# A change to a kernel

A Trainium2 kernel in raw Bass. Each change is traced through the code before it is run; then its result is given, and at the end why.

## The inputs

From the reference program:

~~~python
D_MODEL = 1024
BATCH = 1
SEQ = 1024
DEPTH = 1
HEAD_DIM = 64
FOX_HEADS = 8
DIL_GROUPS = ((128, 1), (512, 4), (2048, 16))
DIL_HEADS_PER_GROUP = 4
N_DIL_GROUPS = len(DIL_GROUPS)
DIL_HEADS = N_DIL_GROUPS * DIL_HEADS_PER_GROUP
QK_HEADS = FOX_HEADS + DIL_HEADS
FOX_WIDTH = FOX_HEADS * HEAD_DIM
DIL_WIDTH = DIL_HEADS * HEAD_DIM
DIL_OUT_WIDTH = DIL_HEADS_PER_GROUP * HEAD_DIM
Q_BLOCK = 128
NUM_BUCKETS = 32
REL_MAX_DISTANCE = 2048
N_GROUPS = 4
EXPERTS_PER_GROUP = 8
N_EXPERTS = N_GROUPS * EXPERTS_PER_GROUP
TOP_K_IN_GROUP = 2
EXPERT_HIDDEN = D_MODEL // 2
MOE_BLOCK = 128
EPS = 1e-6
OFF_FOX_Q = 0
OFF_FOX_K = OFF_FOX_Q + FOX_WIDTH
OFF_FOX_V = OFF_FOX_K + FOX_WIDTH
OFF_FOX_F = OFF_FOX_V + FOX_WIDTH
OFF_DIL_Q = OFF_FOX_F + FOX_HEADS
OFF_DIL_K = OFF_DIL_Q + DIL_WIDTH
OFF_DIL_V = OFF_DIL_K + DIL_WIDTH
OFF_GATE_A = OFF_DIL_V + DIL_WIDTH
OFF_GATE_B = OFF_GATE_A + D_MODEL
N_IN = OFF_GATE_B + D_MODEL
kernel_name = 'hybrid_fox_dilated_hmoe_adaln'
def setup_inputs(seed: int = 0) -> dict:
    key = jax.random.key(seed)
    ks = jax.random.split(key, 21)
    def nrm(k, shape, scale):
        return jax.random.normal(k, shape, jnp.float32) * scale
    return {
        'x': nrm(ks[0], (BATCH, SEQ, D_MODEL), 1.0),
        'c': nrm(ks[1], (BATCH, D_MODEL), 1.0),
        'rel_bias_table': nrm(ks[2], (NUM_BUCKETS, DIL_HEADS), 0.5),
        'w_ada': nrm(ks[3], (DEPTH, D_MODEL, 6 * D_MODEL), D_MODEL ** -0.5),
        'b_ada': nrm(ks[4], (DEPTH, 6 * D_MODEL), 0.02),
        'norm1_g': 1.0 + nrm(ks[5], (DEPTH, D_MODEL), 0.02),
        'w_in': nrm(ks[6], (DEPTH, D_MODEL, N_IN), D_MODEL ** -0.5),
        'b_forget': 3.0 + nrm(ks[7], (DEPTH, FOX_HEADS), 0.1),
        'q_gain': 1.0 + nrm(ks[8], (DEPTH, QK_HEADS, HEAD_DIM), 0.02),
        'k_gain': 1.0 + nrm(ks[9], (DEPTH, QK_HEADS, HEAD_DIM), 0.02),
        'w_branch_a': nrm(ks[10], (DEPTH, FOX_WIDTH, D_MODEL), FOX_WIDTH ** -0.5),
        'w_branch_b': nrm(ks[11], (DEPTH, DIL_OUT_WIDTH, D_MODEL), DIL_OUT_WIDTH ** -0.5),
        'w_out': nrm(ks[12], (DEPTH, D_MODEL, D_MODEL), D_MODEL ** -0.5),
        'norm2_g': 1.0 + nrm(ks[13], (DEPTH, D_MODEL), 0.02),
        'w_router_group': nrm(ks[14], (DEPTH, D_MODEL, N_GROUPS), D_MODEL ** -0.5),
        'b_router_group': nrm(ks[15], (DEPTH, N_GROUPS), 0.01),
        'w_router_expert': nrm(ks[16], (DEPTH, D_MODEL, N_EXPERTS), D_MODEL ** -0.5),
        'b_router_expert': nrm(ks[17], (DEPTH, N_EXPERTS), 0.01),
        'w1': nrm(ks[18], (DEPTH, N_EXPERTS, D_MODEL, EXPERT_HIDDEN), D_MODEL ** -0.5),
        'w3': nrm(ks[19], (DEPTH, N_EXPERTS, D_MODEL, EXPERT_HIDDEN), D_MODEL ** -0.5),
        'w2': nrm(ks[20], (DEPTH, N_EXPERTS, EXPERT_HIDDEN, D_MODEL), EXPERT_HIDDEN ** -0.5),
    }
def setup_inputs(seed=0):
    import zlib
    import numpy as np
    out = dict(_drawn_inputs(seed))
    spreads = {}
    factors = {'norm1_g': 3.046,
     'q_gain': 5.198,
     'k_gain': 4.619,
     'b_router_group': 62.49,
     'b_router_expert': 16.047,
     'norm2_g': 4.147}
    for name, (base, spread) in spreads.items():
        noise = np.random.default_rng([zlib.crc32(name.encode()), seed]).standard_normal(out[name].shape)
        drawn = base * np.exp(spread * noise) if base else spread * noise
        out[name] = __import__('jax').numpy.asarray(drawn.astype(out[name].dtype))
    for name, factor in factors.items():
        out[name] = (out[name] * factor).astype(out[name].dtype)
    return out
~~~

## The kernel

This version passes the check below. Parts that the changes do not touch are left out, as marked.

~~~python
from contextlib import ExitStack
import concourse.bass as bass
from concourse import mybir
from concourse.alu_op_type import AluOpType as ALU
ACT = mybir.ActivationFunctionType
AX = mybir.AxisListType
F32 = mybir.dt.float32
F32R = mybir.dt.float32r
BF16 = mybir.dt.bfloat16
I32 = mybir.dt.int32
U32 = mybir.dt.uint32
P = 128
T = 1024
D = 1024
KT = D // P
NT = T // P
HALF = 512
E = 64
FOX_HEADS, DIL_HEADS, NG = 8, 12, 3
DILATION = (1, 4, 16)
ORDER_STEP = (1, 4, 8)
# ... lines 22 to 26 left out
OFF_GB = OFF_GA + D
N_GROUPS, PER_GROUP = 4, 8
N_EXP = N_GROUPS * PER_GROUP
HID = D // 2
N_ROUTE = N_GROUPS + N_EXP
SLOTS = 128
MAX_BLK = 48
N_OVER = MAX_BLK - N_EXP
# ... lines 35 to 41 stand in the diff
R_PRI4, R_PRI8, R_I32, R_I16, R_BID = 0, 4, 12, 44, 60
K_COLS = K_ROW + R_BID + MAX_BLK
def build(nc, x, c, rel, w_ada, b_ada, n1, w_in, b_f, qg, kg, w_a, w_b, w_out, n2, w_rg, b_rg,
          w_re, b_re, w1, w3, w2, cst, oh, out):
    KB = 1024
    BASE = 16512
    RP, RA, RH, RB, RY, RW, RS, RK = (BASE + v * KB for v in (0, 15, 47, 111, 143, 167, 193, 201))
    ctx = ExitStack()
    with ctx:
        def at(name, shape, dt, offset):
            return nc.alloc_sbuf_tensor_at(name, shape, dt, offset=offset)
        def sems(text):
            return [ctx.enter_context(nc.semaphore(name)) for name in text.split()]
        def dram(name, shape, dt=F32):
# ... lines 56 to 61 left out
        consts = keep("consts", K_COLS)
        ones = keep("ones", P)
        ident = consts[:, K_ID:K_ID + P]
# ... lines 65 to 78 left out
        id_bf = keep("id_bf", P, BF16)
        cm_bf = keep("cm_bf", P, BF16)
# ... lines 81 to 84 left out
        rstd = keep("rstd", NT)
# ... lines 86 to 90 left out
        tab = keep("tab", DIL_HEADS)
# ... lines 92 to 99 left out
        rows = at("rows", [P, P], F32, RB)
        ohs = at("ohs", [P, NG * 384], F32, RB + 512)
        relrow = at("relrow", [4, NG, 384], F32, RB + 6 * KB)
        ada_w = [at(f"ada_w{i}", [P, KT, 256], F32, RW + i * 8 * KB) for i in range(4)]
        ada_row = at("ada_row", [1, 2 * D], F32, RB + 24 * KB)
        ADA_FIRST, ADA_CHUNKS = 2 * D // 256, 6 * D // 256
# ... lines 106 to 151 left out
        g_tmp = [at(f"g_tmp{i}", [P, 2, HALF], F32, RA + 24 * KB + i * 4096) for i in range(2)]
        m_hi = at("m_hi", [P, KT, T], F32R, RH)
        m_lo = at("m_lo", [P, KT, T], F32R, RH + 32 * KB)
        x2 = at("x2", [P, NT, D], F32, RA)
        OC = 256
        o_raw = [at(f"o_raw{i}", [P, KT, OC], F32, RY + i * 8192) for i in range(3)]
        o_hi = [at(f"o_hi{i}", [P, KT, OC], F32R, RW + i * 16384) for i in range(2)]
# ... lines 159 to 165 stand in the diff
        CHUNKS = 12
        e_raw = [at(f"e_raw{i}", [P, 2, HID], F32, RW + i * 4096) for i in range(CHUNKS // 2)]
        e_hi = [at(f"e_hi{i}", [P, 2, HID], F32R, RH + i * 8192) for i in range(CHUNKS)]
        e_lo = [at(f"e_lo{i}", [P, 2, HID], F32R, RH + i * 8192 + 4096) for i in range(CHUNKS)]
        y_e = at("y_e", [P, D], F32, RY)
        gate_act = at("gate_act", [P, HID], F32, RY + 8 * KB)
        act_in = at("act_in", [P, HID], F32, RY + 10 * KB)
        xg = at("xg", [P, D], F32, RY + 12 * KB)
        xT_hi = at("xT_hi", [P, KT, P], F32R, RY + 16 * KB)
# ... lines 175 to 180 left out
        def scratch(name, shape, dt=F32, where=0):
# ... lines 182 to 195 left out
        before = at("before", [P, NT, N_EXP], F32, RY + 19 * KB + 512)
# ... lines 197 to 200 left out
        assert free[1] + 640 <= RW
        exp_cmp = at("exp_cmp", [1, N_OVER, N_EXP], F32, RY + 17 * KB + 512)
        exp_of = at("exp_of", [1, N_OVER], F32, RY + 20 * KB + 512)
        bank = ctx.enter_context(nc.psum_tensor("bank", [P, 8, HALF], F32))
        d_rel = dram("d_rel", [DIL_HEADS, P, 384])
        d_cum = dram("d_cum", [FOX_HEADS * NT, P])
        d_rec = dram("d_rec", [NG, T, 4 * UW])
        d_mod = dram("d_mod", [48, P])
# ... lines 209 to 217 stand in the diff
        rstd_ok, xn_ok, xT_pe, xT_act, h_hi_ok, h_lo_ok = sems(
            "rstd_ok xn_ok xT_pe xT_act h_hi_ok h_lo_ok")
        w_ld = sems("w_ld_a w_ld_b")
        w_hi_ok, w_lo_ok, v_pe, v_ev_act, v_ev_dve = sems(
            "w_hi_ok w_lo_ok v_pe v_ev_act v_ev_dve")
        proj_pe, sq_ok, ss_pe, ln_ok, rs_ok, norm_ok = sems("proj_pe sq_ok ss_pe ln_ok rs_ok norm_ok")
        qkT_hi_ok, qkT_lo_ok = sems("qkT_hi_ok qkT_lo_ok")
        qk_pe, min_ok, exp_ok, turn_pe, pT_act, pT_dve, pv_pe, rden_ok, y_ok, yT_pe, yT_ok = sems(
            "qk_pe min_ok exp_ok turn_pe pT_act pT_dve pv_pe rden_ok y_ok yT_pe yT_ok")
        rec_st = sems("rec_st0 rec_st1")
        fg_ok, fg_act, cum_pe, cum_dve, cumT_pe, cumT_ev, cum_st, cum_ld = sems(
            "fg_ok fg_act cum_pe cum_dve cumT_pe cumT_ev cum_st cum_ld")
        mrec_ld, mrg_d, mrg_e, mrg_y, mrg_pe, mrg_ev = sems("mrec_ld mrg_d mrg_e mrg_y mrg_pe mrg_ev")
        mod_st, gate_ld, y_hi_ok, y_lo_ok = sems("mod_st gate_ld y_hi_ok y_lo_ok")
        ada_ev, adaT_pe, bg_pe, bg_row_ok = sems("ada_ev adaT_pe bg_pe bg_row_ok")
        bg_ld = sems("bg_ld0 bg_ld1")
        g_ld = sems("g_ld0 g_ld1 g_ld2")
        g_hi_ok, g_lo_ok, gate_pe, gate_e, merged_ok = sems("g_hi_ok g_lo_ok gate_pe gate_e merged_ok")
# ... lines 236 to 242 stand in the diff
            "e_hi_ok e_lo_ok e_used xg_ld xgT_pe xT_hi_ok xT_lo_ok")
        idx_ok, ye_end = sems("idx_ok ye_end")
        slot_y = sems(" ".join(f"slot_y{t}" for t in range(NT // 2)))
        sig_e, silu_v, act_ok, actT_pe, aT_hi_ok, aT_lo_ok, ye_act, ye_dve, ye_st = sems(
            "sig_e silu_v act_ok actT_pe aT_hi_ok aT_lo_ok ye_act ye_dve ye_st")
        f_act, f_dve, f_pool, out_st = sems("f_act f_dve f_pool out_st")
# ... lines 249 to 253 left out
            nc.scalar.wait_ge(chain_a, links["a"])
        def link_v(ins):
# ... lines 256 to 261 stand in the diff
            for p in range(2):
                jobs.append(("qk", OFF_DQ + (2 * g + p) * P, OFF_DK + (2 * g + p) * P))
# ... lines 264 to 269 left out
        assert sum(bg_of.values()) == ADA_CHUNKS - ADA_FIRST
# ... lines 271 to 287 left out
        def dve_ada_bg(dve, j):
            for i, n in enumerate(bg_chunks(j)):
                dve.wait_ge(bg_pe, n - ADA_FIRST + 1)
                row = bg_row[n % 4][:, :]
                if n - ADA_FIRST >= 4:
                    dve.wait_ge(mod_st, 16 * (n - ADA_FIRST - 3))
# ... lines 294 to 315 left out
        def act_split(act, j):
            for i, (raw, hi, _) in enumerate(split_parts(j)):
                act.wait_ge(w_ld[i], 16 * (j + 1))
                if j:
                    products_done(act, j - 1)
                nc.scalar.activation(hi, raw, ACT.Copy).then_inc(w_hi_ok, 1)
        def dve_split(dve, j):
            for i, (raw, hi, lo) in enumerate(split_parts(j)):
                dve.wait_ge(w_hi_ok, 2 * j + i + 1)
                nc.vector.tensor_tensor(lo, raw, hi.bitcast(F32), ALU.subtract).then_inc(w_lo_ok, 1)
# ... lines 326 to 511 left out
        def act_pair(act, jp, j):
# ... lines 513 to 521 left out
            def root(n):
# ... lines 523 to 526 left out
                nc.scalar.activation(rs_head[:, :], bank[:, 7, :], ACT.Ln, scale=1.0 / E,
                                     bias=eps_col[:, :]).then_inc(ln_ok, 1)
# ... lines 529 to 557 left out
            def split(n):
# ... lines 559 to 561 left out
                src, dst = normed[n % 2][:, :], placed(qkT_hi[i][:, :], g, half)
                if g > 0:
                    src = src.rearrange("p (n r) -> p n r", r=ORDER_STEP[g])
# ... lines 565 to 595 left out
        def dve_pair(dve, jp, j):
# ... lines 597 to 606 left out
            def split(n):
                i, half = n % 2, n // 2
                src = normed[n % 2][:, :]
                hi, lo = (placed(t[i][:, :], g, half) for t in (qkT_hi, fox_lo if g < 0 else dil_lo))
                if g > 0:
                    src = src.rearrange("p (n r) -> p n r", r=ORDER_STEP[g])
                dve.wait_ge(qkT_hi_ok, 4 * jp + n + 1)
                nc.vector.tensor_tensor(lo, src, hi.bitcast(F32), ALU.subtract).then_inc(qkT_lo_ok, 1)
            def minimum(u):
# ... lines 616 to 632 left out
                nc.vector.tensor_tensor_reduce(out=logits[u % 2][:, 0:kw], in0=s_at(u, kw), in1=add,
                                               scale=1.0, scalar=3e38, op0=ALU.add, op1=ALU.min,
# ... lines 635 to 647 left out
            def result(u):
                q, a, _, _ = units[u]
                src = bank[:, (4, 7)[u % 2], 0:E]
# ... lines 651 to 778 left out
        def act_sig(e, first=False):
# ... lines 780 to 784 left out
            A.activation(gate_act[:, :], gate_act[:, :], ACT.Ln, bias=ones[:, 0:1]).then_inc(sig_e, 1)
            A.wait_ge(sig_e, 3 * e + 2)
            A.activation(gate_act[:, :], gate_act[:, :], ACT.Exp, scale=-1.0).then_inc(sig_e, 1)
        def dve_silu(e):
            V.wait_ge(sig_e, 3 * e + 3)
            V.tensor_tensor(gate_act[:, :], gate_act[:, :], bank[:, 0, :], ALU.mult).then_inc(silu_v, 1)
        def dve_act(e, first=False):
# ... lines 792 to 795 left out
            V.tensor_tensor(act_in[:, :], gate_act[:, :], bank[:, 1, :], ALU.mult).then_inc(act_ok, 1)
# ... lines 797 to 809 left out
        def dve_y(b, place=8):
# ... lines 811 to 813 left out
            V.tensor_copy(y_e[:, HALF:D], bank[:, 3, :]).then_inc(ye_dve, 1)
# ... lines 815 to 878 left out
        def sp_up(sp, step, expert):
            for i in range(8):
                src = (w1_v, w3_v)[i // 4][bass.ds(expert * 8 + 2 * (i % 4), 2), :, :]
                chunk_load(sp, step, i, src.rearrange("k p n -> p k n"))
        def sp_down(sp, step, expert, place=8):
            for i in range(4):
                c = slice(i // 2 * HID, (i // 2 + 1) * HID)
                src = w2_v[bass.ds(expert * 4 + 2 * (i % 2), 2), :, c]
# ... lines 887 to 892 left out
        def pool_gather(pool):
            pool.indirect_dma_start(xg[:, :], None, d_h2, bass.IndirectOffsetOnAxis(ap=idx_now[:, :], axis=0)).then_inc(xg_ld, 16)
        def bc(ap, axis, shape):
            return ap.unsqueeze(axis).to_broadcast([P] + shape)
        def pick(dst, scores, top, priority, groups):
            link_v(V.tensor_reduce(top[:, :], scores, AX.X, ALU.max))
            link_v(V.tensor_tensor(dst[:, :, :], scores, bc(top[:, :], 2, [NT, groups]), ALU.is_equal))
            link_v(V.tensor_tensor(dst[:, :, :], dst[:, :, :], bc(priority, 1, [NT, groups]), ALU.mult))
            link_v(V.tensor_reduce(e_first[:, :], dst[:, :, :], AX.X, ALU.max))
            link_v(V.tensor_tensor(dst[:, :, :], dst[:, :, :], bc(e_first[:, :], 2, [NT, groups]), ALU.is_equal))
        def dve_route():
            row = lambda at, n: consts[:, K_ROW + at:K_ROW + at + n]
            G, EG = N_GROUPS, PER_GROUP
            V.wait_ge(rt_pe, 1)
            link_v(V.tensor_tensor(lg[:, :, :], bank[:, 4, 0:NT * N_ROUTE].rearrange("p (t n) -> p t n", t=NT),
                                   bc(brr[:, :], 1, [NT, N_ROUTE]), ALU.add))
            gl = lg[:, :, 0:G]
            el = lg[:, :, G:].rearrange("p t (g e) -> p t g e", g=G)
# ... lines 911 to 913 left out
            link_v(V.tensor_tensor(pr, el, bc(g_hot[:, :, :], 3, [NT, G, EG]), ALU.mult))
            link_v(V.tensor_reduce(e_in[:, :, :], r_prod[:, :, :].rearrange("p t (g e) -> p t e g", g=G), AX.X, ALU.add))
            pick(hot1, e_in[:, :, :], m_one, row(R_PRI8, EG), EG)
            link_v(V.tensor_scalar(e_next[:, :, :], hot1[:, :, :], -3e38, None, ALU.mult))
# ... lines 918 to 945 left out
            src, dst = 1, 2
            for s in (1, 2, 4, 8, 16):
                V.tensor_copy(over[dst][:, 0:s], over[src][:, 0:s])
                link_v(V.tensor_tensor(over[dst][:, s:], over[src][:, s:], over[src][:, 0:N_EXP - s], ALU.add))
                src, dst = dst, src
# ... lines 951 to 972 left out
            link_v(V.scalar_tensor_tensor(out=rank[:, :, :], in0=rank[:, :, :], scalar=float(MAX_BLK), in1=r_blk[:, :, :],
                                          op0=ALU.mult, op1=ALU.add))
            for k, hot in enumerate((hot1, hot2)):
                for g in range(G):
                    last = V.tensor_tensor(r_mask[:, :, g * EG:(g + 1) * EG], hot[:, :, :],
                                           bc(g_hot[:, :, g], 2, [NT, EG]), ALU.mult)
                link_v(last)
                for value, to in ((rank, sidx_f), (r_prod, dest_f)):
                    link_v(V.tensor_tensor(r_blk[:, :, :], r_mask[:, :, :], value[:, :, :], ALU.mult))
# ... lines 982 to 987 stand in the diff
            A.activation(h2T[:, f, half * HALF:(half + 1) * HALF], bank[:, n % 4, :],
                         ACT.Copy).then_inc(h2_act, 1)
        V = nc.vector
        A = nc.scalar
        def merge_dve(half):
            V.wait_ge(mrec_ld, 48 * (half + 1))
            nm = [mrec[:, :, g, :, E + 1] for g in range(NG)]
            den = [mrec[:, :, g, :, E] for g in range(NG)]
# ... lines 996 to 1021 left out
        def merge_act(half):
            A.wait_ge(mrg_d, half + 1)
            A.activation(msm[:, 4:7, :, :], msm[:, 1:4, :, :], ACT.Exp).then_inc(mrg_e, 1)
        def merge_turn(half):
# ... lines 1026 to 1033 left out
            for f in range(2):
                for t in range(4):
                    mm = pe.transpose(bank[:, 5 + f, t * P:(t + 1) * P], y[:, t, f * P:(f + 1) * P], ident)
            mm.then_inc(mrg_pe, 1)
        def merge_out(half):
            A.wait_ge(mrg_pe, half + 1)
            for f in range(2):
                last = A.activation(y_f[:, 4 + f, half * HALF:(half + 1) * HALF], bank[:, 5 + f, :], ACT.Copy)
# ... lines 1042 to 1054 stand in the diff
                    for i, (raw, src) in enumerate(raw_parts(j)):
                        if j:
                            sp.wait_ge(w_lo_ok, 2 * j)
                        sp.dma_start(raw, src).then_inc(w_ld[i], 16)
# ... lines 1059 to 1068 left out
                if j == J_FOX + 1:
                    sp.wait_ge(rec_st[0], 128 * NG)
                    sp.wait_ge(rec_st[1], 128 * NG)
                    for half in range(2):
                        if half:
                            sp.wait_ge(mrg_y, 1)
                        for g in range(NG):
                            src = d_rec[g, half * HALF:(half + 1) * HALF, :].rearrange("(t p) w -> p t w", p=P)
                            sp.dma_start(mrec[:, :, g, :, :].rearrange("p t h w -> p t (h w)"), src).then_inc(mrec_ld, 16)
# ... lines 1078 to 1087 left out
            for f in range(KT):
                for i, raw, src in g_sources(f):
                    if f:
                        sp.wait_ge(g_lo_ok, 3 * (f - 1) + i + 1)
                    sp.dma_start(raw, src).then_inc(g_ld[i], 16)
                if f == 0:
                    sp.wait_ge(mod_st, 16 * (ADA_CHUNKS - ADA_FIRST))
# ... lines 1095 to 1098 left out
            for cc in range(3):
                sp.dma_start(o_raw[cc][:, :, :], w_out.rearrange("(k p) n -> p k n", p=P)[:, :, cc * OC:(cc + 1) * OC]).then_inc(o_ld[cc], 16)
            sp.wait_ge(merged_ok, 16)
            sp.dma_start(x2[:, :, :], x.rearrange("(t p) n -> p t n", p=P)).then_inc(x2_ld, 16)
# ... lines 1103 to 1105 left out
            sp.dma_start(w_rt[:, :, 0:N_GROUPS], w_rg.rearrange("(k p) n -> p k n", p=P)).then_inc(rt_ld, 16)
            sp.dma_start(w_rt[:, :, N_GROUPS:], w_re.rearrange("(k p) n -> p k n", p=P)).then_inc(rt_ld, 16)
            sp.wait_ge(o_pe, 24)
            for i, r in enumerate((32, 24)):
# ... lines 1110 to 1116 stand in the diff
            sp_down(sp, 1, 0)
            sp.wait_ge(dest_ok, 1)
            more = sp.value_load(blk_exp[0:1, MAX_BLK:MAX_BLK + 1], min_val=N_EXP - 3, max_val=MAX_BLK - 4)
# ... lines 1120 to 1126 left out
            for t in range(NT):
                sp.wait_ge(f_pool, t + 1)
                sp.dma_start(out[t * P:(t + 1) * P, :], x2[:, t, :]).then_inc(out_st, 16)
            sp.wait_ge(out_st, 16 * NT)
        @block.gpsimd
        def _(pool):
            pool.memset(ones[:, :], 1.0).then_inc(pool_set, 1)
            pool.memset(eps_col[:, :], EPS).then_inc(pool_set, 1)
            pool.wait_ge(rel_ev, 1)
            for g in range(NG):
                pool.dma_start(d_rel[4 * g:4 * g + 4, :, :], relrow[:, g, :].unsqueeze(1).to_broadcast([4, P, 384])).then_inc(rel_st, 16)
            pool.wait_ge(rel_st, 48)
            row = P * 384
            for h in range(DIL_HEADS):
                if h < 8:
                    src = bass.AP(d_rel.tensor, offset=h * row + 127, ap=[[383, P], [1, 256]])
                    pool.dma_start(bias01[:, h, :], src).then_inc(bias_ld, 16)
                else:
                    src = bass.AP(d_rel.tensor, offset=h * row + 255, ap=[[383, P], [1, P]])
                    pool.dma_start(bias2[:, h - 8, :], src).then_inc(bias_ld, 16)
# ... lines 1147 to 1156 left out
            for n in range(ADA_FIRST, ADA_CHUNKS + 2):
                c = slice(n * 256, (n + 1) * 256)
                if n < ADA_CHUNKS:
                    if n - ADA_FIRST >= 2:
                        pool.wait_ge(bg_row_ok, n - ADA_FIRST - 1)
                    else:
                        pool.wait_ge(h_lo_ok, 2 * KT)
                    pool.dma_start(bg_w[n % 2][:, :, :], w_ada.rearrange("(k p) n -> p k n", p=P)[:, :, c]).then_inc(bg_ld[n % 2], 16)
                    pool.dma_start(bg_b[n % 2][:, :], b_ada[c].rearrange("(a b) -> a b", a=1)).then_inc(bg_ld[n % 2], 16)
                    if bg_gain(n):
                        g = slice(c.start - 4 * D, c.stop - 4 * D)
                        pool.dma_start(bg_g[n % 2][:, :], n2[g].rearrange("(a b) -> a b", a=1)).then_inc(bg_ld[n % 2], 16)
                if n - ADA_FIRST >= 2:
                    m = n - 2
                    pool.wait_ge(bg_row_ok, m - ADA_FIRST + 1)
# ... lines 1172 to 1176 left out
                    pool.indirect_dma_start(d_slot, bass.IndirectOffsetOnAxis(ap=sidx[:, i:i + 1], axis=0),
                                            tok_id[:, t:t + 1], None).then_inc(scat, 16)
# ... lines 1179 to 1186 stand in the diff
            pool_gather(pool)
            pool_index(pool, 2)
# ... lines 1189 to 1197 left out
            for t in range(NT):
                pool.wait_ge(f_dve, 2 * t + 2)
                pool.tensor_tensor(x2[:, t, :], x2[:, t, :], y_sum[t % 4][:, :], ALU.add).then_inc(f_pool, 1)
        @block.scalar
# ... lines 1202 to 1212 stand in the diff
            A.dma_start(brr[:, 0:N_GROUPS], b_rg.partition_broadcast(P)).then_inc(small_ld, 16)
            A.dma_start(brr[:, N_GROUPS:], b_re.partition_broadcast(P)).then_inc(small_ld, 16)
            act.wait_ge(rowsT_pe, 1)
            A.activation(col[:, :], bank[:, 0, 0:N_ROWS], ACT.Copy).then_inc(col_ok, 1)
            act.wait_ge(col_ok, 1)
            A.activation(silu_t[:, :], col[:, C_C:C_C + KT], ACT.Exp, scale=-1.0).then_inc(silu_e, 1)
            act.wait_ge(pool_set, 2)
# ... lines 1220 to 1222 left out
            link_a(A.activation(rstd[:, :], ssq[:, :], ACT.Ln, scale=1.0 / D, bias=eps_col[:, :]))
            A.activation(rstd[:, :], rstd[:, :], ACT.Exp, scale=-0.5).then_inc(rstd_ok, 1)
            for n in range(ADA_FIRST):
                act.wait_ge(ada_pe, n + 1)
                A.activation(ada_row[:, n * 256:(n + 1) * 256], bank[0:1, 4 + n % 4, 0:256], ACT.Copy).then_inc(ada_ev, 1)
# ... lines 1228 to 1239 stand in the diff
                    ev_values(act, act_copy, j, vj, 0, v_ev_act)
                    vj += 1
                    if j >= J_FOX:
                        merge_act(j - J_FOX)
                    act_split(act, j + 1)
                    if j == J_FOX + 1:
                        merge_out(0)
                        act.wait_ge(fg_ok, 1)
                        link_a(A.activation(fg[3][:, :, :], fg[2][:, :, :], ACT.Exp, scale=-1.0))
                        A.activation(fg[4][:, :, :], fg[3][:, :, :], ACT.Ln, bias=ones[:, 0:1]).then_inc(fg_act, 1)
# ... lines 1250 to 1255 left out
            for f in range(KT):
# ... lines 1257 to 1265 left out
                for half in range(2):
                    n = 2 * f + half
                    act.wait_ge(gate_pe, 4 * n + 2)
# ... lines 1269 to 1274 stand in the diff
            A.activation(o_hi[0][:, :, :], o_raw[0][:, :, :], ACT.Copy).then_inc(o_hi_ok, 1)
            for k in range(KT):
                A.activation(m_hi[:, k, :], merged[:, k, :], ACT.Copy).then_inc(m_hi_ok, 1)
            for cc in range(1, 4):
                act.wait_ge(o_ld[cc % 3], 32 if cc == 3 else 16)
                if cc >= 2:
                    act.wait_ge(o_pe, 8 * (cc - 1))
                A.activation(o_hi[cc % 2][:, :, :], o_raw[cc % 3][:, :, :], ACT.Copy).then_inc(o_hi_ok, 1)
            for t in range(NT):
                act.wait_ge(o_done, 24 + t + 1)
# ... lines 1285 to 1294 stand in the diff
            act.wait_ge(r_d, 2)
            A.activation(m_ex[:, :], m_ex[:, :], ACT.Exp).then_inc(r_a, 1)
            act.wait_ge(o_pe, 32)
# ... lines 1298 to 1309 left out
            for t in range(NT):
                act.wait_ge(slot_y[t // 2], 64)
# ... lines 1312 to 1328 stand in the diff
            dve.wait_ge(adaT_pe, 1)
            link_v(V.tensor_tensor(mod[:, :], bank[:, 3, 0:16], col[:, C_BADA:C_BADA + 16], ALU.add))
            V.scalar_tensor_tensor(out=scale1[:, :], in0=mod[:, 8:16], scalar=1.0, in1=col[:, C_N1:C_N1 + KT],
                                   op0=ALU.add, op1=ALU.mult).then_inc(scl_ok, 1)
# ... lines 1333 to 1344 stand in the diff
                if kind == "v":
                    dve_ada_bg(dve, j)
# ... lines 1347 to 1350 left out
                    dve_split(dve, j + 1)
                    if j == J_FOX + 1:
# ... lines 1353 to 1356 left out
                        V.scalar_tensor_tensor(out=fg[2][:, :, :], in0=fg[1][:, :, :], scalar=-1.0,
                                               in1=fg[1][:, :, :], op0=ALU.mult, op1=ALU.max).then_inc(fg_ok, 1)
# ... lines 1359 to 1372 left out
            for f in range(KT):
# ... lines 1374 to 1380 left out
                g_split_lo(f, 2)
# ... lines 1382 to 1390 stand in the diff
                                    ALU.add).then_inc(merged_ok, 1)
# ... lines 1392 to 1397 left out
            for cc in range(4):
                if cc < 3:
                    dve.wait_ge(o_hi_ok, cc + 2)
                    V.tensor_tensor(o_lo[(cc + 1) % 2][:, :, :], o_raw[(cc + 1) % 3][:, :, :],
                                    o_hi[(cc + 1) % 2][:, :, :].bitcast(F32), ALU.subtract).then_inc(o_lo_ok, 1)
                if cc == 0:
                    dve.wait_ge(gate_ld, 32)
                    dve.wait_ge(x2_ld, 16)
                c = slice(cc * OC, (cc + 1) * OC)
                for t in range(NT):
# ... lines 1408 to 1423 stand in the diff
            dve_xT(0)
# ... lines 1425 to 1432 left out
            for t in range(NT):
# ... lines 1434 to 1437 left out
                V.scalar_tensor_tensor(out=y_sum[t % 4][:, :], in0=y_slot[2 * t + 1][:, :], scalar=wts[:, NT + t:NT + t + 1],
                                       in1=y_slot[2 * t][:, :], op0=ALU.mult, op1=ALU.add).then_inc(f_dve, 1)
                dve.wait_ge(f_dve, 2 * t + 1)
# ... lines 1441 to 1456 stand in the diff
                for k in range(KT):
                    mm = nc.tensor.matmul(bank[0:1, 4 + n % 4, 0:256], silu_c[:, k:k + 1], ada_w[n % 4][:, k, :],
                                          start=(k == 0), stop=(k == KT - 1))
                mm.then_inc(ada_pe, 1)
            pe.wait_ge(ada_ev, ADA_FIRST)
            pe.wait_ge(rel_ev, 1)
            for i in range(2 * KT):
                mm = nc.tensor.matmul(bank[:, 3, i:i + 1], ada_row[:, i * P:(i + 1) * P], ones[0:1, 0:1],
# ... lines 1465 to 1468 left out
            for n in range(2 * KT):
# ... lines 1470 to 1472 left out
                for t in range(4):
# ... lines 1474 to 1480 stand in the diff
                    pe_values(pe, j, vj, j // 3 if j < J_FOX else -1)
                    vj += 1
                    if j == J_FOX + 1:
# ... lines 1484 to 1487 left out
                        nc.tensor.matmul(bank[:, 4, 64:128], ones[:, :], fg[5][:, :, :].rearrange("p h t -> p (h t)"),
                                         start=True, stop=True).then_inc(cum_pe, 1)
                        pe.wait_ge(cum_dve, 1)
                        nc.tensor.transpose(bank[0:64, 4, P:2 * P], fg[2][:, :, :].rearrange("p h t -> p (h t)"),
                                            ident).then_inc(cumT_pe, 1)
# ... lines 1493 to 1522 left out
            for k in range(KT):
                pe.wait_ge(m_lo_ok, k + 1)
                for t in range(NT):
                    mm = three(bank[:, t, 0:OC], (m_hi[:, k, t * P:(t + 1) * P], m_lo[:, k, t * P:(t + 1) * P]),
                               (o_hi[0][:, k, :], o_lo[0][:, k, :]), k == 0, k == KT - 1)
                    if k == KT - 1:
                        mm.then_inc(o_pe, 1)
            for cc in range(1, 4):
                pe.wait_ge(o_lo_ok, cc + 1)
                for t in range(NT):
                    pe.wait_ge(o_done, 8 * (cc - 1) + t + 1)
                    for k in range(KT):
                        mm = three(bank[:, t, (cc % 2) * OC:(cc % 2 + 1) * OC],
# ... lines 1536 to 1558 stand in the diff
            nc.tensor.matmul(bank[:, 5, 0:NT * N_EXP], tri_strict, mask, start=True, stop=True)
            nc.tensor.matmul(bank[:, 6, 0:NT * N_EXP], ones[:, :], mask, start=True, stop=True).then_inc(rank_pe, 1)
# ... lines 1561 to 1572 left out
    half, far = 16, 2048
# ... lines 1574 to 1621 left out
        args.append(nc.dram_tensor(name, a.shape, mybir.dt.from_np(a.dtype), kind="ExternalInput").ap())
# ... lines 1623 to 1626 left out
~~~

## The check

Each version is built for the chip and then run in the instruction-level simulator with its race detector on. The run must end, and the outputs must be finite and agree with the reference within bounds. A version can fail by a data race, a semaphore race, a deadlock, NaN or inf, wrong values, a read of memory that it has not written, or a refusal by the build. The simulator fills memory that was never written with NaN and refuses most reads of bytes that still belong to an earlier tile.

## Change 1, to the kernel above

~~~diff
--- before.py
+++ after.py
@@ -35,7 +35,7 @@
 UW = E + 2
 BIG = 1e30
 EXP_AND_LN = 6
-N_SMALL = 12
+N_ROWS_LD, N_SMALL = 7, 5
 EPS = 1e-6
 C_C, C_N1, C_N2, C_BADA, C_QG, C_KG, N_ROWS = 0, 8, 16, 24, 72, 82, 92
 K_ID, K_CM, K_BO, K_TI, K_TS, K_ROW = 0, 128, 256, 384, 512, 640
@@ -159,7 +159,9 @@
         o_lo = [at(f"o_lo{i}", [P, KT, OC], F32R, RW + i * 16384 + 8192) for i in range(2)]
         o_tmp = at("o_tmp", [P, 2, OC], F32, RB + 28 * KB)
         o_junk = at("o_junk", [P, D], F32, RW)
-        xn2 = [at(f"xn2_{i}", [P, D], F32, RY + i * 4096) for i in range(4)]
+        XN = 6
+        xn2 = [at(f"xn2_{i}", [P, D], F32, where)
+               for i, where in enumerate([RY + i * 4096 for i in range(4)] + [RY + 20 * KB, RW + 4 * KB])]
         mod2_row = [at(f"mod2_row{i}", [P, D], F32, RW + 8 * KB + i * 4096) for i in range(2)]
         w_rt = at("w_rt", [P, KT, N_ROUTE], F32, RY + 16 * KB)
         h2T = at("h2T", [P, KT, T], F32, RB)
@@ -209,9 +211,9 @@
         d_h2 = dram("d_h2", [T, D])
         d_slot = dram("d_slot", [SLOTS * MAX_BLK, 1], I32)
         d_y = dram("d_y", [MAX_BLK * SLOTS, D])
-        (small_ld, pool_set, bf_set, rowsT_pe, col_ok, silu_e, rel_pe, rel_ev, rel_st, bias_ld,
+        (rows_ld, small_ld, pool_set, bf_set, rowsT_pe, col_ok, silu_e, rel_pe, rel_ev, rel_st, bias_ld,
          ada_pe, mod_ok, scl_ok, chain_a, chain_v) = sems(
-            "small_ld pool_set bf_set rowsT_pe col_ok silu_e rel_pe rel_ev rel_st bias_ld "
+            "rows_ld small_ld pool_set bf_set rowsT_pe col_ok silu_e rel_pe rel_ev rel_st bias_ld "
             "ada_pe mod_ok scl_ok chain_a chain_v")
         tile_ld = sems(" ".join(f"tile_ld{t}" for t in range(NT // 2)))
         ada_ld = sems(" ".join(f"ada_ld{i}" for i in range(4)))
@@ -236,7 +238,7 @@
         x2_ld, m_hi_ok, m_lo_ok, o_hi_ok, o_lo_ok, o_pe, o_done = sems("x2_ld m_hi_ok m_lo_ok o_hi_ok o_lo_ok o_pe o_done")
         o_ld = sems("o_ld0 o_ld1 o_ld2")
         rs2_ok, mod2_ld, xn2_ok, h2_pe, h2_act, rt_ld, rt_pe = sems("rs2_ok mod2_ld xn2_ok h2_pe h2_act rt_ld rt_pe")
-        xn_st = sems("xn_st0 xn_st1 xn_st2 xn_st3")
+        h2_st = sems("h2_st0 h2_st1 h2_st2")
         r_d, r_a, rank_pe, tok_ok, slot_z, scat, slot_ld, dest_ok = sems("r_d r_a rank_pe tok_ok slot_z scat slot_ld dest_ok")
         e_ld = sems(" ".join(f"e_ld{i}" for i in range(CHUNKS // 2)))
         e_hi_ok, e_lo_ok, e_used, xg_ld, xgT_pe, xT_hi_ok, xT_lo_ok = sems(
@@ -256,6 +258,9 @@
             links["v"] += 1
             ins.then_inc(chain_v, 1)
             nc.vector.wait_ge(chain_v, links["v"])
+        small_rows = [(C_C, c.rearrange("(a b) -> a b", b=P)), (C_N1, n1.rearrange("(a b) -> a b", b=P)),
+                      (C_N2, n2.rearrange("(a b) -> a b", b=P)), (C_BADA, b_ada.rearrange("(a b) -> a b", b=P)),
+                      (C_QG, qg.rearrange("(a b) e -> a (b e)", b=2)), (C_KG, kg.rearrange("(a b) e -> a (b e)", b=2))]
         jobs = []
         for g in range(NG):
             jobs.append(("v", OFF_DV + g * 4 * E, 4 * E))
@@ -982,6 +987,17 @@
                     link_v(V.tensor_reduce(to[:, k * NT:(k + 1) * NT], r_blk[:, :, :], AX.X, ALU.add))
             V.tensor_copy(sidx[:, :], sidx_f[:, :])
             V.tensor_copy(dest[:, :], dest_f[:, :]).then_inc(dest_ok, 1)
+        def dve_norm2(dve, t):
+            dve.wait_ge(rs2_ok, t + 1)
+            if t == 0:
+                dve.wait_ge(mod2_ld, 32)
+            if t >= XN:
+                dve.wait_ge(h2_st[t - XN], 16)
+                dve.wait_ge(h2_pe, KT)
+            tile = xn2[t % XN]
+            link_v(V.scalar_tensor_tensor(out=tile[:, :], in0=x2[:, t, :], scalar=rstd[:, t:t + 1],
+                                          in1=mod2_row[0][:, :], op0=ALU.mult, op1=ALU.mult))
+            V.tensor_tensor(tile[:, :], tile[:, :], mod2_row[1][:, :], ALU.add).then_inc(xn2_ok, 1)
         def h2_evac_act(n):
             half, f = n // KT, n % KT
             A.wait_ge(h2_pe, n + 1)
@@ -1042,13 +1058,17 @@
             last.then_inc(mrg_ev, 1)
         @block.sync
         def _(sp):
+            sp.dma_start(consts[:, :], cst).then_inc(rows_ld, 16)
+            for r0, src in small_rows[3:6]:
+                sp.dma_start(rows[r0:r0 + src.shape[0], :], src).then_inc(rows_ld, 16)
+            w_ada_v = w_ada.rearrange("(k p) n -> p k n", p=P)
+            for n in range(4):
+                sp.dma_start(ada_w[n][:, :, :], w_ada_v[:, :, n * 256:(n + 1) * 256]).then_inc(ada_ld[n], 16)
             for t in range(0, NT, 2):
                 sp.dma_start(xt[:, t:t + 2, :], x[t * P:(t + 2) * P, :].rearrange("(t p) n -> p t n", p=P)).then_inc(tile_ld[t // 2], 16)
-            for n in range(ADA_FIRST):
-                if n >= 4:
-                    sp.wait_ge(ada_pe, n - 3)
-                sp.dma_start(ada_w[n % 4][:, :, :],
-                             w_ada.rearrange("(k p) n -> p k n", p=P)[:, :, n * 256:(n + 1) * 256]).then_inc(ada_ld[n % 4], 16)
+            for n in range(4, ADA_FIRST):
+                sp.wait_ge(ada_pe, n - 3)
+                sp.dma_start(ada_w[n % 4][:, :, :], w_ada_v[:, :, n * 256:(n + 1) * 256]).then_inc(ada_ld[n % 4], 16)
             sp.wait_ge(ada_pe, ADA_FIRST)
             for j in range(len(jobs) + 1):
                 if j < len(jobs):
@@ -1110,7 +1130,7 @@
                 sp.dma_start(mod2_row[i][:, :], d_mod[r:r + 8, :].rearrange("a b -> (a b)").partition_broadcast(P)).then_inc(mod2_ld, 16)
             for t in range(NT):
                 sp.wait_ge(xn2_ok, t + 1)
-                sp.dma_start(d_h2[t * P:(t + 1) * P, :], xn2[t % 4][:, :]).then_inc(xn_st[t % 4], 16)
+                sp.dma_start(d_h2[t * P:(t + 1) * P, :], xn2[t % XN][:, :]).then_inc(h2_st[min(t, 2)], 16)
             sp.wait_ge(o_pe, 32)
             sp_up(sp, 0, 0)
             sp_up(sp, 1, 1)
@@ -1179,8 +1199,8 @@
             pool.wait_ge(scat, 16 * 2 * NT)
             pool.dma_start(slot_tok[:, :], slots_v).then_inc(slot_ld, 16)
             pool.wait_ge(slot_ld, 16)
-            for i in range(4):
-                pool.wait_ge(xn_st[i], 32)
+            for i in range(3):
+                pool.wait_ge(h2_st[i], 16 * (1 if i < 2 else NT - 2))
             pool_index(pool, 0, first=True)
             pool_gather(pool)
             pool_index(pool, 1)
@@ -1202,11 +1222,8 @@
         def _(act):
             act.add_instruction(mybir.InstLoadActFuncSet(name=nc.get_next_instruction_name(),
                                                          act_func_set_id=EXP_AND_LN, engine=act.engine))
-            A.dma_start(consts[:, :], cst).then_inc(small_ld, 16)
-            for r0, src in ((C_C, c.rearrange("(a b) -> a b", b=P)), (C_N1, n1.rearrange("(a b) -> a b", b=P)),
-                            (C_N2, n2.rearrange("(a b) -> a b", b=P)), (C_BADA, b_ada.rearrange("(a b) -> a b", b=P)),
-                            (C_QG, qg.rearrange("(a b) e -> a (b e)", b=2)), (C_KG, kg.rearrange("(a b) e -> a (b e)", b=2))):
-                A.dma_start(rows[r0:r0 + src.shape[0], :], src).then_inc(small_ld, 16)
+            for r0, src in small_rows[0:3]:
+                A.dma_start(rows[r0:r0 + src.shape[0], :], src).then_inc(rows_ld, 16)
             A.dma_start(ohs[0:33, :], oh).then_inc(small_ld, 16)
             A.dma_start(tab[0:32, :], rel).then_inc(small_ld, 16)
             A.dma_start(bfr[:, :], b_f.partition_broadcast(P)).then_inc(small_ld, 16)
@@ -1228,12 +1245,13 @@
             act.wait_ge(scl_ok, 1)
             for n in range(2 * KT):
                 f, half = n // 2, n % 2
+                if n == 10:
+                    act_split(act, 0)
                 act.wait_ge(xT_pe, n + 1)
                 if n >= 2:
                     act.wait_ge(h_lo_ok, n - 1)
                 A.activation(h_tmp[n % 2][:, :], bank[:, n % 4, :], ACT.Identity, scale=scale1[:, f:f + 1],
                              bias=mod[:, f:f + 1]).then_inc(xT_act, 1)
-            act_split(act, 0)
             vj = 0
             for j, (kind, _, _) in enumerate(jobs):
                 if kind == "v":
@@ -1269,6 +1287,10 @@
                     if n >= 2:
                         act.wait_ge(merged_ok, n - 1)
                     A.activation(g_tmp[n % 2][:, :, :], bank[:, 4 * half:4 * half + 2, :], ACT.Exp, scale=-1.0).then_inc(gate_e, 1)
+                    act.wait_ge(gate_e, 3 * n + 1)
+                    A.activation(g_tmp[n % 2][:, :, :], g_tmp[n % 2][:, :, :], ACT.Ln, bias=ones[:, 0:1]).then_inc(gate_e, 1)
+                    act.wait_ge(gate_e, 3 * n + 2)
+                    A.activation(g_tmp[n % 2][:, :, :], g_tmp[n % 2][:, :, :], ACT.Exp, scale=-1.0).then_inc(gate_e, 1)
             act.wait_ge(gate_pe, 64)
             act.wait_ge(merged_ok, 16)
             act.wait_ge(o_ld[0], 16)
@@ -1285,10 +1307,7 @@
                 link_a(A.activation(o_junk[:, :], x2[:, t, :], ACT.Square, accum_out=ssq[:, t:t + 1]))
                 link_a(A.activation(rstd[:, t:t + 1], ssq[:, t:t + 1], ACT.Ln, scale=1.0 / D, bias=eps_col[:, :]))
                 A.activation(rstd[:, t:t + 1], rstd[:, t:t + 1], ACT.Exp, scale=-0.5).then_inc(rs2_ok, 1)
-                if t >= 4:
-                    for f in range(2 * (t - 4), 2 * (t - 4) + 2):
-                        h2_evac_act(f)
-            for n in range(NT, 2 * NT):
+            for n in range(2 * KT):
                 h2_evac_act(n)
             act.wait_ge(r_d, 1)
             A.activation(g_ex[:, :, :], g_ex[:, :, :], ACT.Exp).then_inc(r_a, 1)
@@ -1312,17 +1331,17 @@
                 A.activation(y_slot[2 * t][:, :], y_slot[2 * t][:, :], ACT.Copy, scale=wts[:, t:t + 1]).then_inc(f_act, 1)
         @block.vector
         def _(dve):
-            dve.wait_ge(small_ld, 16 * N_SMALL)
-            link_v(V.memset(tab[32:33, :], 1.0))
-            V.tensor_copy(id_bf[:, :], ident).then_inc(bf_set, 1)
-            V.tensor_copy(cm_bf[:, :], consts[:, K_CM:K_CM + P]).then_inc(bf_set, 1)
-            dve.wait_ge(rel_pe, 1)
-            V.tensor_copy(relrow[:, :, :], bank[0:4, 1:4, 0:384]).then_inc(rel_ev, 1)
             dve.wait_ge(silu_e, 1)
             link_v(V.tensor_scalar(silu_t[:, :], silu_t[:, :], 1.0, None, ALU.add))
             link_v(V.reciprocal(silu_t[:, :], silu_t[:, :]))
             V.tensor_tensor(silu_c[:, :], col[:, C_C:C_C + KT], silu_t[:, :], ALU.mult).then_inc(col_ok, 1)
             V.tensor_scalar(qgain[:, :], col[:, C_QG:C_QG + 10], -(E ** -0.5), None, ALU.mult).then_inc(col_ok, 1)
+            dve.wait_ge(small_ld, 16 * N_SMALL)
+            V.memset(tab[32:33, :], 1.0).then_inc(bf_set, 1)
+            V.tensor_copy(id_bf[:, :], ident).then_inc(bf_set, 1)
+            V.tensor_copy(cm_bf[:, :], consts[:, K_CM:K_CM + P]).then_inc(bf_set, 1)
+            dve.wait_ge(rel_pe, 1)
+            V.tensor_copy(relrow[:, :, :], bank[0:4, 1:4, 0:384]).then_inc(rel_ev, 1)
             dve.wait_ge(rstd_ok, 1)
             for t in range(NT):
                 V.tensor_scalar(xt[:, t, :], xt[:, t, :], rstd[:, t:t + 1], None, ALU.mult).then_inc(xn_ok, 1)
@@ -1333,12 +1352,13 @@
             for n in range(2 * KT):
                 f, half = n // 2, n % 2
                 t = slice(half * HALF, (half + 1) * HALF)
+                if n == 10:
+                    dve_split(dve, 0)
                 dve.wait_ge(xT_act, n + 1)
                 V.tensor_copy(h_hi[:, f, t], h_tmp[n % 2][:, :]).then_inc(h_hi_ok, 1)
                 dve.wait_ge(h_hi_ok, n + 1)
                 V.tensor_tensor(h_lo[:, f, t], h_tmp[n % 2][:, :], h_hi[:, f, t].bitcast(F32),
                                 ALU.subtract).then_inc(h_lo_ok, 1)
-            dve_split(dve, 0)
             dve.wait_ge(bias_ld, 16 * DIL_HEADS)
             vj = 0
             for j, (kind, _, _) in enumerate(jobs):
@@ -1382,9 +1402,7 @@
                 for half in range(2):
                     n = 2 * f + half
                     g = g_tmp[n % 2]
-                    dve.wait_ge(gate_e, n + 1)
-                    link_v(V.tensor_scalar(g[:, :, :], g[:, :, :], 1.0, None, ALU.add))
-                    link_v(V.reciprocal(g[:, :, :], g[:, :, :]))
+                    dve.wait_ge(gate_e, 3 * n + 3)
                     dve.wait_ge(gate_pe, 4 * n + 4)
                     link_v(V.tensor_tensor(g[:, :, :], g[:, :, :], bank[:, 4 * half + 2:4 * half + 4, :], ALU.mult))
                     V.tensor_tensor(merged[:, f, half * HALF:(half + 1) * HALF], g[:, 0, :], g[:, 1, :],
@@ -1408,16 +1426,9 @@
                     dve.wait_ge(o_pe, 8 * cc + t + 1)
                     link_v(V.tensor_tensor(o_tmp[:, t % 2, :], bank[:, t, (cc % 2) * OC:(cc % 2 + 1) * OC], gate_row[0][:, c], ALU.mult))
                     V.tensor_tensor(x2[:, t, c], x2[:, t, c], o_tmp[:, t % 2, :], ALU.add).then_inc(o_done, 1)
-            for t in range(NT):
-                dve.wait_ge(rs2_ok, t + 1)
-                if t >= 4:
-                    dve.wait_ge(xn_st[t % 4], 16)
-                    dve.wait_ge(h2_pe, 8)
-                if t == 0:
-                    dve.wait_ge(mod2_ld, 32)
-                link_v(V.scalar_tensor_tensor(out=xn2[t % 4][:, :], in0=x2[:, t, :], scalar=rstd[:, t:t + 1],
-                                              in1=mod2_row[0][:, :], op0=ALU.mult, op1=ALU.mult))
-                V.tensor_tensor(xn2[t % 4][:, :], xn2[t % 4][:, :], mod2_row[1][:, :], ALU.add).then_inc(xn2_ok, 1)
+                    if cc == 3 and t:
+                        dve_norm2(dve, t - 1)
+            dve_norm2(dve, NT - 1)
             dve_route()
             for i in range(8):
                 chunk_lo(0, i, first=True)
@@ -1441,16 +1452,19 @@
                 V.tensor_tensor(y_sum[t % 4][:, :], y_sum[t % 4][:, :], gate_row[1][:, :], ALU.mult).then_inc(f_dve, 1)
         @block.tensor
         def _(pe):
-            pe.wait_ge(small_ld, 16 * N_SMALL)
+            pe.wait_ge(rows_ld, 16 * N_ROWS_LD)
             nc.tensor.transpose(bank[:, 0, 0:N_ROWS], rows[0:N_ROWS, :], ident[0:N_ROWS, 0:N_ROWS]).then_inc(rowsT_pe, 1)
-            pe.wait_ge(pool_set, 2)
-            pe.wait_ge(chain_v, 1)
-            for g in range(NG):
-                mm = nc.tensor.matmul(bank[0:4, 1 + g, 0:384], tab[0:33, 4 * g:4 * g + 4],
-                                      ohs[0:33, g * 384:(g + 1) * 384], start=True, stop=True)
-            mm.then_inc(rel_pe, 1)
             pe.wait_ge(col_ok, 2)
             for n in range(ADA_FIRST):
+                if n == 4:
+                    pe.wait_ge(pool_set, 2)
+                    pe.wait_ge(bf_set, 1)
+                    pe.wait_ge(small_ld, 16 * N_SMALL)
+                    for g in range(NG):
+                        mm = nc.tensor.matmul(bank[0:4, 1 + g, 0:384], tab[0:33, 4 * g:4 * g + 4],
+                                          ohs[0:33, g * 384:(g + 1) * 384],
+                                          start=True, stop=True)
+                    mm.then_inc(rel_pe, 1)
                 pe.wait_ge(ada_ld[n % 4], 16 * (n // 4 + 1))
                 if n >= 4:
                     pe.wait_ge(ada_ev, n - 3)
@@ -1474,7 +1488,7 @@
                     mm = nc.tensor.transpose(bank[:, n % 4, t * P:(t + 1) * P], xt[:, 4 * half + t, f * P:(f + 1) * P], ident)
                 mm.then_inc(xT_pe, 1)
             pe.wait_ge(h_lo_ok, 2 * KT)
-            pe.wait_ge(bf_set, 2)
+            pe.wait_ge(bf_set, 3)
             vj = 0
             for j, (kind, _, _) in enumerate(jobs):
                 if kind == "v":
@@ -1536,23 +1550,25 @@
                                    (m_hi[:, k, t * P:(t + 1) * P], m_lo[:, k, t * P:(t + 1) * P]),
                                    (o_hi[cc % 2][:, k, :], o_lo[cc % 2][:, k, :]), k == 0, k == KT - 1)
                     mm.then_inc(o_pe, 1)
-            for n in range(2 * KT):
-                half, f = n // KT, n % KT
+            for half in range(2):
                 pe.wait_ge(xn2_ok, 4 * half + 4)
-                if n < 4:
-                    pe.wait_ge(o_done, 24 + n + 1)
-                else:
-                    pe.wait_ge(h2_act, n - 3)
-                for t in range(4):
-                    mm = nc.tensor.transpose(bank[:, n % 4, t * P:(t + 1) * P], xn2[t][:, f * P:(f + 1) * P], ident)
-                mm.then_inc(h2_pe, 1)
-            pe.wait_ge(h2_act, 16)
-            pe.wait_ge(o_done, 32)
-            pe.wait_ge(rt_ld, 32)
-            for t in range(NT):
-                for k in range(KT):
-                    mm = nc.tensor.matmul(bank[:, 4, t * N_ROUTE:(t + 1) * N_ROUTE], h2T[:, k, t * P:(t + 1) * P],
-                                          w_rt[:, k, :], start=(k == 0), stop=(k == KT - 1))
+                for f in range(KT):
+                    n = half * KT + f
+                    if n < 4:
+                        pe.wait_ge(o_done, 24 + n + 1)
+                    else:
+                        pe.wait_ge(h2_act, n - 3)
+                    for t in range(4):
+                        mm = nc.tensor.transpose(bank[:, n % 4, t * P:(t + 1) * P],
+                                                 xn2[(4 * half + t) % XN][:, f * P:(f + 1) * P], ident)
+                    mm.then_inc(h2_pe, 1)
+                pe.wait_ge(h2_act, KT * (half + 1))
+                pe.wait_ge(o_done, 32)
+                pe.wait_ge(rt_ld, 32)
+                for t in range(4 * half, 4 * half + 4):
+                    for k in range(KT):
+                        mm = nc.tensor.matmul(bank[:, 4, t * N_ROUTE:(t + 1) * N_ROUTE], h2T[:, k, t * P:(t + 1) * P],
+                                              w_rt[:, k, :], start=(k == 0), stop=(k == KT - 1))
             mm.then_inc(rt_pe, 1)
             pe.wait_ge(r_d, 3)
             mask = r_mask[:, :, :].rearrange("p t e -> p (t e)")
~~~

### Trace

1. The diff in order:
   - `N_SMALL` 12 becomes `N_ROWS_LD, N_SMALL = 7, 5`.
   - `xn2` grows from four tiles to six, adding `RY + 20 KB` and `RW + 4 KB`.
   - `rows_ld` is new, and `xn_st` (four) becomes `h2_st` (three).
   - `small_rows` is new. `dve_norm2` replaces the old norm loop.
   - SP loads consts, three row sets and four `ada_w` chunks before `xt`.
   - SP stores `d_h2` from `xn2[t % XN]` on `h2_st`, and Pool waits follow.
   - ACT loads three row sets.
   - `act_split(0)` and `dve_split(0)` move to n == 10.
   - Gate sigmoid moves to Exp, Ln, Exp, with three `gate_e` per n.
   - ACT evacuates `h2T` after all rstd.
   - The DVE start is reordered, and `bf_set` counts 3.
   - DVE norm2 runs inside the cc == 3 loop.
   - PE moves the rel matmuls to n == 4, and does transposes and routing per half.

2. Start counts. `rows_ld` gets consts, `small_rows[3:6]` and `small_rows[0:3]`: 1 + 3 + 3 = 7, so 112. `small_ld` keeps ohs, tab, bfr and two brr loads: 5, so 80. The total is the old 12. Both are waited at full value, so no partial count is trusted.

3. Start order. Is `tab[32:33]` set before the rel matmuls? PE waits `bf_set` 1, whose first increment is the memset, and `small_ld` 80 covers rows 0 to 31. `id_bf` reads consts after `silu_e`, which follows `col_ok`, `rowsT_pe` and `rows_ld`. The rel matmuls write banks 1 to 3, while ada uses banks 4 to 7. `pe.wait_ge(rel_ev, 1)` still precedes the bank 3 use. DVE needs `rel_pe`, and PE at n = 4 needs only the memset, which stands earlier on DVE. No cycle.

4. SP start. Chunks 0 to 3 go out without a wait; n = 4 waits `ada_pe` 1 and n = 7 waits 4. The slots match.

5. Split moved to n == 10. ACT signals `w_hi_ok` before waiting `xT_pe` 11; DVE has finished n = 9 and waits `w_hi_ok` 1 and 2. ACT needs `w_ld`, which SP issues after the ada matmuls. There is no cycle. Whether the raw, hi and lo tiles of `split_parts(0)` overlap live tiles is in lines left out, so nothing is charged here.

6. Gate. For n = 0, ACT makes `gate_e` 1, 2, 3, with waits on 1 and 2 between dependent steps; DVE waits 3n + 3 = 3. For n = 15 the last value is 48. exp(-ln(1 + exp(-x))) is the sigmoid. ACT still waits `merged_ok` n - 1 before reusing `g_tmp`. Closed.

7. Norm2 and deadlock. In cc = 3, t = 7 the add raises `o_done` to 32, and only then does `dve_norm2(6)` wait `h2_st[0]` 16 and `h2_pe` 8. PE half 0 needs `xn2_ok` 4 and `o_done` 25 to 28, then `h2_act` 1 to 4 for n = 4 to 7. ACT starts evacuation after `o_done` 32 and all eight rstd, none of which depends on norm2(6). PE reaches `h2_pe` 8, and DVE continues. Tile 7 waits `h2_st[1]`. No cycle.

8. Tile rotation. t = 6 and 7 take slots 0 and 1, whose stores (single-DMA semaphores) and half 0 transposes are done. Half 1 reads slots 4, 5, 0, 1, which are right. `h2_st[2]` collects t = 2 to 7, and Pool waits 96 = 16 * 6, the full count.

9. Early writes to the tiles during cc = 3. `o_raw[0]` (RY to RY + 8 KB) was reloaded for cc 3, and DVE subtracted from it in its cc = 2 trip, after `o_hi_ok` 4. PE waits `o_lo_ok` 4 before its cc = 3 matmuls and DVE waits `o_pe` 25 before its first norm2 write, so slots 0 and 1 are free. Slot 5, RW + 4 KB to 8 KB, lies in `o_hi[0]`, last read by the cc = 2 matmuls. `o_pe` of 25 or more in the cc = 3 trips covers them. `o_junk` ends at RW + 4 KB and `mod2_row` starts at RW + 8 KB. The first writes are safe.

10. PE routing. Half 0 matmuls write bank 4 after `o_done` 32, and transposes use banks 0 to 3 under `h2_act` n - 3. Half 0 `h2T` is complete at `h2_act` 8; ACT then writes the other columns. `o_tmp` lies on `h2T[7]` half 0, but evacuation follows `o_done` 32. Closed.

11. Who next writes slot 5? `e_raw[i]` is at `RW + i * 4096` with shape `[P, 2, HID]` F32, 4096 bytes. So `e_raw[1]` is RW + 4 KB to 8 KB, exactly `xn2[5]`. SP does:
   `sp.wait_ge(xn2_ok, t + 1)` and the store for t = 0 to 7, then `sp.wait_ge(o_pe, 32)`, then `sp_up(sp, 0, 0)`, whose i = 1 chunk belongs in the second of six raw buffers.

12. Does anything in that prefix order slot 5's readers before that load? There are two readers. The PE transposes n = 8 to 15 read `xn2[5]` for t = 1 of half 1; they begin only after `xn2_ok` 8 and, from n = 8, after `h2_act` 5 and on. The store of t = 5 reads it on `h2_st[2]`. SP holds `xn2_ok` 8, which says the tile was written, and `o_pe` 32, raised by the output matmuls before any half 1 transpose. Neither `h2_pe` 16 nor `h2_st[2]` is awaited by SP in the printed lines. The Trainium skill's DMA page says two DMAs on one engine or queue are not ordered without a completion semaphore, so the store does not protect itself by its place either.

13. Was this safe before? Formerly `e_raw[0]` met `o_junk`, and `e_raw[2]`, `e_raw[3]` met `mod2_row`; their last uses precede `xn2_ok` 8. `o_hi` and `o_lo` are covered by `o_pe` 32. The transposed tiles lay in RY, outside `e_raw`, so SP needed no `h2_pe`. The body of `chunk_load` is left out; the explicit `o_pe` wait outside it shows that the first-use guard is placed by the caller.

14. A second place: `before` spans RY + 19.5 KB to 20.5 KB and meets slot 4 at RY + 20 KB. DVE route work follows `rt_pe`, which covers the PE reads of slot 4, but the t = 4 store on `h2_st[2]` has no visible DVE wait. `before`'s writer is in left-out lines, so this is only a possible second race.

15. Weighing. The start, gate, rotation and deadlock questions close. The load into `e_raw[1]` against PE's half 1 reads of `xn2[5]`, and against the t = 5 store, has no ordering on any printed line. The load is issued about when those transposes begin. The forecast is a data race in SBUF, met before any wrong value could be compared; the remaining doubt is the unprinted `chunk_load`.

Verdict before the run: it fails with a data race (chance of passing: 9 in 100).

### Result

The version failed with a data race.

~~~text
RaceCondition: Single-core race (core 0)
READ(xn2_5_177) without proper synchronization with prior op WRITE(e_raw1_183) that updates e_ld1 to 16, but this READ only waited on e_ld1 >= 0. The prior op is SDMA packets on HWDGE queue of SP (qSPDynamicHW) engines 0,1,2,3,4,5,6,7,8,9,10,11,12,13,14,15 (#157 on engine 0).
Prior Instruction I-531 :  SP DMACopy out=[dt.float32@e_raw1_183_set:[[1024, 128], [512, 2], [1, 512]]] in=[dt.float32@in_w1_set+131072:[[512, 128], [65536, 2], [1, 512]]] queue=qSPDynamicHW mode=Copy oob_is_err=True cce_op=AluOpType.bypass single_packet=False ant_dge_precooked=True  update:S[e_ld1]+=16
Current Instruction I-12785 :  PE Matmult out=[dt.float32@bank_set+128:[[4096, 128], [1, 128]]] in=[dt.float32@consts_49_set:[[748, 128], [1, 128]], dt.float32@xn2_5_177_set:[[1024, 128], [1, 128]]] start_tensor_calc=True stop_tensor_calc=True is_transpose=True tile_size=(128, 128) tile_position=(0, 0) 
~~~

## Trying a fix

Steps 11 and 12 found it: READ(xn2_5_177) is PE's transpose I-12785, the prior WRITE(e_raw1_183) is SP's load I-531, raising e_ld1 to 16. SP needs `h2_pe` 16 and `h2_st[2]` 96 first. Step 14's store likewise needs a DVE wait; its writer is likely DVE.

~~~diff
--- before.py
+++ after.py
@@ -1133,4 +1133,6 @@
                 sp.dma_start(d_h2[t * P:(t + 1) * P, :], xn2[t % XN][:, :]).then_inc(h2_st[min(t, 2)], 16)
             sp.wait_ge(o_pe, 32)
+            sp.wait_ge(h2_pe, 2 * KT)
+            sp.wait_ge(h2_st[2], 16 * (NT - 2))
             sp_up(sp, 0, 0)
             sp_up(sp, 1, 1)
@@ -1430,4 +1432,5 @@
                         dve_norm2(dve, t - 1)
             dve_norm2(dve, NT - 1)
+            dve.wait_ge(h2_st[2], 16 * (NT - 2))
             dve_route()
             for i in range(8):
~~~

`h2_pe` 16 follows the last transpose, and `h2_st[2]` 96 is the full count of six stores, so both readers of `xn2[5]` finish before `e_raw[1]` is loaded. The transposes need only `xn2_ok`, `h2_act`, `o_done` and `rt_ld`, all supplied without the expert loads, so no cycle arises. DVE waits only for stores it has already released. The doubt left is an unprinted writer over `xn2[4]` at `RY + 20 * KB`. Chance of passing: 85 in 100.

The patched version passed the check.

The patched version was not run on a chip. Waiting for `h2_pe` 16 cures the reported race. SP's `h2_st[2]` wait, whose need was asserted but not shown, and the DVE wait, a guess at a left-out writer, were not tested alone. SP's waits hold all the chunks of `sp_up`, although only the load into `e_raw[1]` meets `xn2[5]`; `o_pe` 32 before them is now redundant.

## Why change 1 failed

The deciding rule is that a load must be ordered after every earlier use of the bytes it overwrites. Before the change all four `xn2` tiles lay in RY, so `o_pe` 32 sufficed for this region; with `xn2[5]` there, PE still reads it after `o_pe` 32 is raised. A chip could be harmed: engines run independently, per the Trainium skill's architecture page, so w1 bytes could be transposed into `h2T` (not run).

The trace in hindsight. Steps 11 and 12 decided it. Step 11 rested on the left-out `chunk_load`; the message confirmed its chunk and buffer.

For the t = 5 store, steps 12 and 15 are too strong. Within one ring a later packet's write comes after an earlier packet's read; there is no such order across engines. The pair is therefore open only where the two DMAs put the same bytes on different engines, and the run did not report it.

Step 14's pair rested on a left-out writer. The patched version's `dve.wait_ge(h2_st[2], 16 * (NT - 2))` puts every later DVE write after that store; whether the pair was a race in the failing version is not shown. Step 5's overlap question was not reported in either run.

To carry over. When a change moves a tile to a new address, find which later tile takes those bytes and check that its load waits on the moved tile's last reader, not on the semaphore that says the tile was written or that guarded the old occupant.
